# Transformer block with adaptive modulation, attention, gated convolution and convolutional feed-forward

A Trainium2 kernel in Tile, and a series of changes to it. Each change is traced through the code, then its result is given.

The kernel walks a list of weight slots: 60 for `w_in` (0 to 59), 16 for `w_out` (60 to 75), then `w_up` and `w_down`. In iteration `i` ScalarE and VectorE split the weights of slot `i + LA` into `hi` and `lo` around the tasks registered for `i`, then `go` issues the matmuls of slot `i`, and last come the `Ada` tiles in `extra[i]`. Weights arrive on the sync queue through four `raw` tiles, accumulators live in eight PSUM banks of tag `b`, and most intermediates share 52 slots of tag `t2k`. An `Ada` group accumulates either on TensorE in a bank or on VectorE in a `t2k` tile, and is finished by `evac` and then by `cols` or `spread` in later code. The generated semaphores order every reader after its writer, and a slot is reused only when the last reader of its earlier tile is done.

## The inputs

The reference program's inputs, by name, type and shape:

~~~text
x: float32 [1, 256, 2048]
c: float32 [1, 2048]
w_ada: float32 [1, 2048, 12288]
b_ada: float32 [1, 12288]
norm1_g: float32 [1, 2048]
w_in: float32 [1, 2048, 6144]
q_norm_g: float32 [1, 128]
k_norm_g: float32 [1, 128]
conv_w: float32 [1, 3, 1024]
conv_b: float32 [1, 1024]
attn_out_g: float32 [1, 1024]
conv_out_g: float32 [1, 1024]
w_out: float32 [1, 2048, 2048]
norm2_g: float32 [1, 2048]
w_ffn_up: float32 [1, 2048, 11264]
ffn_conv_w: float32 [1, 3, 11264]
ffn_conv_b: float32 [1, 11264]
w_ffn_down: float32 [1, 5632, 2048]
~~~

## The kernel

This version passes the check below.

~~~python
from contextlib import ExitStack
import concourse.bass as bass
import concourse.tile as tile
from concourse import mybir
from concourse.masks import make_identity
from concourse._compat import with_exitstack
F32 = mybir.dt.float32
F32R = mybir.dt.float32r
AF = mybir.ActivationFunctionType
ALU = mybir.AluOpType
AX = mybir.AxisListType
P = 128
D = 2048
S = 256
NK = D // P
ATT = 1024
HD = 128
NH = 8
DFF = 5632
EPS = 1e-6
SCALE = HD ** -0.5
NEG = -1e30
SH1, SC1, G1, SH2, SC2, G2 = range(6)
@with_exitstack
def tile_block(
    ctx: ExitStack,
    tc: tile.TileContext,
    x, c, w_ada, b_ada, norm1_g, w_in, q_norm_g, k_norm_g, conv_w, conv_b,
    attn_out_g, conv_out_g, w_out, norm2_g, w_up, fcw, fcb, w_down, out,
):
    nc = tc.nc
    mm = nc.tensor.matmul
    act = nc.scalar.activation
    V = nc.vector
    const = ctx.enter_context(tc.tile_pool(name="const", bufs=1))
    sb = ctx.enter_context(tc.tile_pool(name="sb", bufs=1))
    ps = ctx.enter_context(tc.tile_pool(name="ps", bufs=1, space=bass.MemoryType.PSUM))
    ctx.enter_context(tc.manual_schedule())
    def bank(name):
        return ps.tile([P, 512], F32, tag="b", bufs=8, name=name)
    def t2k(name, dt=F32):
        return sb.tile([P, 512], dt, tag="t2k", bufs=N_T2K, name=name)
    def t1k(name, dt=F32):
        return sb.tile([P, 256], dt, tag="t1k", bufs=N_T1K, name=name)
    def small(n, name):
        return sb.tile([P, n], F32, tag="small", bufs=16, name=name, padded_shape=[P, 32])
    N_T2K, N_T1K, N_RAW, N_HL = 52, 8, 4, 3
    def rows(name, srcs):
        n = sum(r for _, r in srcs)
        t = const.tile([n, P], F32, name=name)
        at = 0
        for src, r in srcs:
            nc.scalar.dma_start(t[at:at + r, :], src.rearrange("(r p) -> r p", p=P))
            at += r
        return t, n
    vc, _ = rows("vc", [(c[0], 16)])
    ident = const.tile([P, P], F32, name="ident")
    make_identity(nc, ident)
    ones = const.tile([P, P], F32, name="ones")
    nc.vector.memset(ones, 1.0)
    c32 = const.tile([P, P], F32, name="c32")
    nc.vector.memset(c32, 1.0 / 32.0)
    mask = const.tile([P, 384], F32, name="mask")
    nc.gpsimd.memset(mask, 0.0)
    for a in (0, 256):
        nc.gpsimd.affine_select(out=mask[:, a:a + 128], in_=mask[:, a:a + 128],
                                compare_op=ALU.is_ge, fill=NEG, base=0,
                                pattern=[[-1, 128]], channel_multiplier=1)
    def to_cols(v, n, name):
        p = bank("pv_" + name)
        nc.tensor.transpose(p[:, :n], v[:n, :], ident[:n, :n])
        t = const.tile([P, n], F32, name=name)
        V.tensor_copy(t, p[:, :n])
        return t
    def rsqrt_a(ss, n, scale):
        m, t = small(n, "rsm"), small(n, "rst")
        V.tensor_scalar(m, ss, scale, EPS, op0=ALU.mult, op1=ALU.add)
        act(t, m, AF.Sqrt)
        return m, t
    def rsqrt_b(r, m, t):
        V.reciprocal(out=r, in_=t)
        V.scalar_tensor_tensor(out=t, in0=r, scalar=-0.5, in1=r, op0=ALU.mult, op1=ALU.mult)
        V.tensor_tensor(out=t, in0=t, in1=m, op=ALU.mult)
        V.scalar_tensor_tensor(out=r, in0=t, scalar=1.5, in1=r, op0=ALU.add, op1=ALU.mult)
    def rsqrt(r, ss, n, scale):
        rsqrt_b(r, *rsqrt_a(ss, n, scale))
    pending, ready = [], []
    def want(issue):
        pending.append(issue)
    def load_next():
        if pending:
            t = sb.tile([P, 4, 512], F32, tag="raw", bufs=N_RAW, name="raw")
            pending.pop(0)(t)
            ready.append(t)
    def take():
        t = ready.pop(0)
        return t
    def w_load(w, k0, nk, cols):
        def issue(t):
            if len(cols) == 1:
                a, n = cols[0]
                nc.sync.dma_start(
                    t[:, :nk, :n], w[0, k0 * P:(k0 + nk) * P, a:a + n].rearrange("(k p) f -> p k f", p=P))
            else:
                at = 0
                for a, n in cols:
                    nc.sync.dma_start(
                        t[:, :nk, at:at + n],
                        w[0, k0 * P:(k0 + nk) * P, a:a + n].rearrange("(k p) f -> p k f", p=P))
                    at += n
        return issue
    splits, halfway = [], []
    def split_hi(nk):
        t = take()
        hi = sb.tile([P, 4, 512], F32R, tag="hi", bufs=N_HL, name="hi")
        act(hi[:, :nk], t[:, :nk], AF.Copy)
        halfway.append((t, hi, nk))
    def split_lo():
        t, hi, nk = halfway.pop(0)
        lo = sb.tile([P, 4, 512], F32R, tag="lo", bufs=N_HL, name="lo")
        V.tensor_tensor(out=lo[:, :nk], in0=t[:, :nk], in1=hi[:, :nk].bitcast(F32), op=ALU.subtract)
        splits.append((hi, lo))
        load_next()
    csil = const.tile([P, NK], F32, name="csil")
    crep = const.tile([P, NK, 32], F32, name="crep")
    A1 = const.tile([P, NK], F32, name="A1")
    B1 = const.tile([P, NK], F32, name="B1")
    A2 = const.tile([P, NK], F32, name="A2")
    B2 = const.tile([P, NK], F32, name="B2")
    class Ada:
        def __init__(self, part, c0, pe, n=512):
            self.part, self.c0, self.pe, self.n = part, c0, pe, n
            self.rows = 2048 // n
            self.tiles = NK // self.rows
            self.nch = n // P
            self.acc = None
        def want(self, r):
            a = self.part * D + self.c0 * P
            k0 = r * self.rows
            def issue(t):
                nc.sync.dma_start(self.view(t), w_ada[0, k0 * P:(k0 + self.rows) * P, a:a + self.n]
                                  .rearrange("(k p) f -> p k f", p=P))
            return issue
        def view(self, t):
            return t.rearrange("p a b -> p (a b)").rearrange("p (k f) -> p k f", f=self.n)
        def consume(self, r):
            t = self.view(take())
            if self.pe:
                if r == 0:
                    self.acc = bank(f"ada{self.part}_{self.c0}")[:, :self.n]
                for j in range(self.rows):
                    q = 32 * (j % 4)
                    mm(self.acc[q:q + 32, :], crep[:, self.rows * r + j, :], t[:, j, :],
                       start=(r == 0 and j < 4), stop=(r == self.tiles - 1 and j >= self.rows - 4),
                       tile_position=(0, q))
            else:
                if r == 0:
                    self.acc = t2k(f"ada{self.part}_{self.c0}")[:, :self.n]
                for j in range(self.rows):
                    i = self.rows * r + j
                    if i == 0:
                        V.tensor_scalar(self.acc, t[:, j, :], csil[:, i:i + 1], None, op0=ALU.mult)
                    else:
                        V.scalar_tensor_tensor(out=self.acc, in0=t[:, j, :], scalar=csil[:, i:i + 1],
                                               in1=self.acc, op0=ALU.mult, op1=ALU.add)
            load_next()
        def evac(self):
            if self.pe:
                ev = t2k(f"adae{self.part}_{self.c0}")[:, :self.n]
                act(ev, self.acc, AF.Copy)
                self.acc = ev
            if self.part in (G1, G2):
                self.bias = t2k(f"gb{self.part}_{self.c0}")
                a = self.part * D + self.c0 * P
                nc.sync.dma_start(self.bias, b_ada[0:1, a:a + self.n].to_broadcast([P, self.n]))
        def cols(self):
            m = self.nch
            p = bank(f"adac{self.part}_{self.c0}")
            for k in range(m):
                nc.tensor.transpose(p[:, k * P:(k + 1) * P], self.acc[:, k * P:(k + 1) * P], ident)
            z = small(4, "adaz")[:, :m]
            if self.pe:
                V.tensor_reduce(out=z, in_=p[:, :self.n].rearrange("p (k j r) -> p k j r", j=4, r=32)[:, :, :, 0],
                                axis=AX.X, op=ALU.add)
            else:
                for k in range(m):
                    act(self.acc[:, k * P:(k + 1) * P], p[:, k * P:(k + 1) * P], AF.Copy,
                        accum_out=z[:, k:k + 1])
            b = bcol[:, self.part * NK + self.c0:self.part * NK + self.c0 + m]
            s = slice(self.c0, self.c0 + m)
            if self.part in (SH1, SH2):
                V.tensor_tensor(out=(B1 if self.part == SH1 else B2)[:, s], in0=z, in1=b, op=ALU.add)
            else:
                A, g = (A1, g1n) if self.part == SC1 else (A2, g2n)
                V.scalar_tensor_tensor(out=z, in0=z, scalar=1.0, in1=b, op0=ALU.add, op1=ALU.add)
                V.tensor_tensor(out=A[:, s], in0=z, in1=g[:, s], op=ALU.mult)
        def spread(self):
            p = bank(f"adab{self.part}_{self.c0}")
            mm(p, c32 if self.pe else ones, self.acc, start=True, stop=True)
            V.tensor_tensor(out=self.bias, in0=p, in1=self.bias, op=ALU.add)
            gB[self.part, self.c0 // 4] = self.bias
    gB = {}
    slots, tasks, extra = [], {}, {}
    def at(i, f, *a):
        tasks.setdefault(i, []).append((f, a))
    hT = {}
    pacc = {}
    mainp = {}
    QK = ["q0", "k0", "v0", "q1", "k1", "v1"]
    CV = ["c0", "x0", "g0", "c1", "x1", "g1"]
    COL = {"q0": 0, "q1": 1, "k0": 2, "k1": 3, "v0": 4, "v1": 5, "g0": 6, "g1": 7, "c0": 8, "c1": 9,
           "x0": 10, "x1": 11}
    ORDER = QK + CV
    SLICES = [(0, 4), (4, 10), (10, 16)]
    def halves(v):
        return v[:, :256], v[:, 256:]
    def mm_tok(key, hi, lo, kts, nk, first, last, by_t=False):
        if first:
            mainp[key] = [bank(f"m{key}{t}") for t in range(2)]
        order = [(k, t) for t in range(2) for k in range(nk)] if by_t else [(k, t) for k in range(nk) for t in range(2)]
        for k, t in order:
            o = mainp[key][t]
            a, b = (v[:, t * P:(t + 1) * P] for v in kts[k])
            mm(o, a, hi[:, k], start=(first and k == 0), stop=False)
            mm(o, a, lo[:, k], start=False, stop=False)
            mm(o, b, hi[:, k], start=False, stop=(last and k == nk - 1))
    def evac_in(f, si):
        for t in range(2):
            p = mainp[f, si][t]
            if si == 0:
                pacc[f, t] = t2k(f"pa_{f}{t}")
                act(pacc[f, t], p, AF.Copy)
            else:
                V.tensor_tensor(out=pacc[f, t], in0=p, in1=pacc[f, t], op=ALU.add)
    in_last = {}
    for si, (ka, kb) in enumerate(SLICES):
        for f in ORDER:
            n = 4 if kb - ka == 4 else 3
            for k in range(ka, kb, n):
                first, last = k == ka, k + n == kb
                def go(hi, lo, f=f, si=si, k=k, n=n, first=first, last=last):
                    mm_tok((f, si), hi, lo, [halves(hT[k + j]) for j in range(n)], n, first, last)
                slots.append((w_load(w_in, k, n, [(COL[f] * 512, 512)]), n, go))
            at(len(slots), evac_in, f, si)
            if si == 2:
                in_last[f] = len(slots)
    N_IN = len(slots)
    mixT = {}
    x1, x1T = {}, {}
    ss2 = const.tile([P, 4, 2], F32, name="ss2")
    rAC = {}
    def load_x():
        for t in range(2):
            for f in range(4):
                x1[t, f] = t2k(f"x1_{t}{f}")
                nc.sync.dma_start(x1[t, f], x[0, t * P:(t + 1) * P, f * 512:(f + 1) * 512])
    def evac_a(f):
        for t in range(2):
            y = t2k(f"y{f}{t}")
            V.scalar_tensor_tensor(out=y, in0=mainp["A", f][t], scalar=rAC["A"][:, t:t + 1], in1=gB[G1, f],
                                   op0=ALU.mult, op1=ALU.mult)
            V.tensor_tensor(out=x1[t, f], in0=y, in1=x1[t, f], op=ALU.add)
    def evac_c(f):
        for t in range(2):
            y = t2k(f"z{f}{t}")
            V.scalar_tensor_tensor(out=y, in0=mainp["C", f][t], scalar=rAC["C"][:, t:t + 1], in1=gB[G1, f],
                                   op0=ALU.mult, op1=ALU.mult)
            V.tensor_tensor(out=x1[t, f], in0=y, in1=x1[t, f], op=ALU.add)
    def evac_out(f):
        ys = [t2k(f"y{f}{t}") for t in range(2)]
        for t in range(2):
            act(ys[t], mainp["A", f][t], AF.Copy, scale=rAC["A"][:, t:t + 1])
        for t in range(2):
            y = ys[t]
            V.scalar_tensor_tensor(out=y, in0=mainp["C", f][t], scalar=rAC["C"][:, t:t + 1], in1=y,
                                   op0=ALU.mult, op1=ALU.add)
            V.tensor_tensor(out=y, in0=y, in1=gB[G1, f], op=ALU.mult)
            V.tensor_tensor(out=x1[t, f], in0=y, in1=x1[t, f], op=ALU.add)
    def sq_out(f):
        for t in range(2):
            act(t2k("x1s"), x1[t, f], AF.Square, accum_out=ss2[:, f, t:t + 1])
    def tr_out(f):
        for h in range(2):
            p = bank(f"x1t{f}{h}")
            for k in range(2):
                for t in range(2):
                    nc.tensor.transpose(p[:, k * 256 + t * P:k * 256 + (t + 1) * P],
                                        x1[t, f][:, (2 * h + k) * P:(2 * h + k + 1) * P], ident)
            x1T[f * 2 + h] = t2k(f"x1T{f}{h}")
            act(x1T[f * 2 + h], p, AF.Copy)
    def ss_part():
        V.tensor_reduce(out=ss2[:, 3], in_=ss2[:, :3].rearrange("p f t -> p t f"), axis=AX.X, op=ALU.add)
        V.tensor_scalar(ss2[:, 3], ss2[:, 3], 1.0 / D, EPS, op0=ALU.mult, op1=ALU.add)
        act(small(2, "pre"), ss2[:, 3], AF.Sqrt)
    seq = [(g, part, k) for part, k0 in (("A", 0), ("C", 8)) for k in (k0, k0 + 4) for g in (0, 1)]
    seq += [(g, part, k) for g in (2, 3) for part, k0 in (("A", 0), ("C", 8)) for k in (k0, k0 + 4)]
    for n, (f, part, k) in enumerate(seq):
        def go(hi, lo, part=part, f=f, k=k, tf=n == len(seq) - 1):
            mm_tok((part, f), hi, lo, [halves(mixT[k + j]) for j in range(4)], 4, k % 8 == 0, k % 8 == 4, tf)
        slots.append((w_load(w_out, k, 4, [(f * 512, 512)]), 4, go))
        i = len(slots)
        if f < 3 and k == 12:
            at(i, evac_out, f)
            at(i + 1, sq_out, f)
            at(i + 2, tr_out, f)
        elif f == 3 and k == 4:
            at(i, evac_a, f)
            at(i, ss_part)
    N_OUT = len(slots)
    h2T, gT, zp = {}, {}, {}
    rB = const.tile([P, 256], F32, name="rB")
    def norm2():
        m, q, r = small(2, "n2m"), small(2, "n2q"), small(2, "n2r")
        for t in range(2):
            act(t2k("x1s"), x1[t, 3], AF.Square, accum_out=q[:, t:t + 1])
        V.scalar_tensor_tensor(out=m, in0=q, scalar=1.0 / D, in1=ss2[:, 3], op0=ALU.mult, op1=ALU.add)
        act(q, m, AF.Sqrt)
        rsqrt_b(r, m, q)
        d = t1k("n2d")
        for t in range(2):
            V.tensor_scalar(d[:, t * P:(t + 1) * P], ident, r[:, t:t + 1], None, op0=ALU.mult)
        p = bank("n2b")
        mm(p[:, :256], ones, d, start=True, stop=True)
        V.tensor_copy(rB, p[:, :256])
    def h2_chunks(ks):
        ts = {}
        for n in range(len(ks) + 1):
            if n < len(ks):
                k = ks[n]
                xt = x1T[k // 2][:, (k % 2) * 256:(k % 2) * 256 + 256]
                t = ts[k] = t1k("h2f")
                V.scalar_tensor_tensor(out=t, in0=xt, scalar=A2[:, k:k + 1], in1=rB, op0=ALU.mult, op1=ALU.mult)
                h2T[k] = t2k(f"h2_{k}", F32R)
                act(h2T[k][:, :256], t, AF.Identity, bias=B2[:, k:k + 1])
            if n:
                k = ks[n - 1]
                V.scalar_tensor_tensor(out=h2T[k][:, 256:], in0=ts[k], scalar=B2[:, k:k + 1],
                                       in1=h2T[k][:, :256].bitcast(F32), op0=ALU.add, op1=ALU.subtract)
    at(N_OUT, evac_c, 3)
    at(N_OUT, norm2)
    at(N_OUT, h2_chunks, range(8))
    at(N_OUT + 1, tr_out, 3)
    ub, uy = {}, {}
    def up_sum(grp):
        new = grp not in ub
        c = [t2k(f"ub{grp}") for _ in range(2)]
        for ft in range(4):
            act(c[ft // 2][:, (ft % 2) * 256:(ft % 2) * 256 + 256], zp[grp][ft][:, 256:], AF.Copy)
        for ft in range(4):
            d = c[ft // 2][:, (ft % 2) * 256:(ft % 2) * 256 + 256]
            V.tensor_tensor(out=d, in0=zp[grp][ft][:, :256], in1=d, op=ALU.add)
        if new:
            ub[grp] = c
        else:
            for a, b in zip(ub[grp], c):
                V.tensor_tensor(out=a, in0=a, in1=b, op=ALU.add)
        del zp[grp]
    def up_conv(grp):
        uy[grp] = [t2k(f"uy{grp}") for _ in range(2)]
        for w in range(2):
            for j in range(2):
                i = w * 44 + 2 * grp + j
                b, y = (v[w][:, j * 256:(j + 1) * 256] for v in (ub[grp], uy[grp]))
                act(y, b, AF.Identity, bias=fcols[3][:, i:i + 1], scale=fcols[2][:, i:i + 1])
        for w in range(2):
            for j in range(2):
                i = w * 44 + 2 * grp + j
                b, y = (v[w][:, j * 256:(j + 1) * 256] for v in (ub[grp], uy[grp]))
                V.scalar_tensor_tensor(out=y[:, 1:], in0=b[:, :255], scalar=fcols[1][:, i:i + 1], in1=y[:, 1:],
                                       op0=ALU.mult, op1=ALU.add)
                V.scalar_tensor_tensor(out=y[:, 2:], in0=b[:, :254], scalar=fcols[0][:, i:i + 1], in1=y[:, 2:],
                                       op0=ALU.mult, op1=ALU.add)
        del ub[grp]
        act(uy[grp][0], uy[grp][0], AF.Silu)
    def up_gate(grp):
        g, u = uy.pop(grp)
        V.tensor_tensor(out=g, in0=g, in1=u, op=ALU.mult)
        hi, lo = t2k(f"gh{grp}", F32R), t2k(f"gl{grp}", F32R)
        act(hi, g, AF.Copy)
        V.tensor_tensor(out=lo, in0=g, in1=hi.bitcast(F32), op=ALU.subtract)
        for j in range(2):
            gT[2 * grp + j] = (hi[:, j * 256:(j + 1) * 256], lo[:, j * 256:(j + 1) * 256])
    dacc = {}
    def evac_down(seg, f):
        for t in range(2):
            p = mainp["D", seg, f][t]
            if seg == 0:
                dacc[t, f] = t2k(f"da{t}{f}")
                act(dacc[t, f], p, AF.Copy)
            elif seg < len(SEGS) - 1:
                V.tensor_tensor(out=dacc[t, f], in0=p, in1=dacc[t, f], op=ALU.add)
            else:
                y = t2k(f"d{f}{t}")
                V.tensor_tensor(out=y, in0=p, in1=gB[G2, f], op=ALU.mult)
                V.tensor_tensor(out=y, in0=y, in1=x1[t, f], op=ALU.add)
                nc.sync.dma_start(out[0, t * P:(t + 1) * P, f * 512:(f + 1) * 512], y)
    def gate_down(f):
        for t in range(2):
            V.tensor_tensor(out=dacc[t, f], in0=dacc[t, f], in1=gB[G2, f], op=ALU.mult)
            V.tensor_tensor(out=x1[t, f], in0=dacc[t, f], in1=x1[t, f], op=ALU.add)
    SEGS = [(0, 8), (8, 13), (13, 18), (18, 22)]
    for seg, (ga, gb_) in enumerate(SEGS):
        for ks in ([(0, 8), (8, 16)] if seg == 0 else [(0, 16)]):
            if ks == (8, 16):
                UP_2 = len(slots)
            for grp in range(ga, gb_):
                for k in range(ks[0], ks[1], 4):
                    def go(hi, lo, grp=grp, k=k, ks=ks):
                        if k == ks[0]:
                            zp[grp] = [bank(f"z{grp}_{ft}") for ft in range(4)]
                        for j in range(4):
                            xt = h2T[k + j]
                            first, last = k + j == ks[0], k + j == ks[1] - 1
                            for ft in range(4):
                                o = zp[grp][ft]
                                wh, wl = hi[:, j, ft * P:(ft + 1) * P], lo[:, j, ft * P:(ft + 1) * P]
                                if last:
                                    mm(o[:, :256], wl, xt[:, :256], start=False, stop=False)
                                mm(o, wh, xt, start=first, stop=last)
                                if not last:
                                    mm(o[:, :256], wl, xt[:, :256], start=False, stop=False)
                    slots.append((w_load(w_up, k, 4, [(grp * 256, 256), (DFF + grp * 256, 256)]), 4, go))
                at(len(slots), up_sum, grp)
                if ks[1] == 16:
                    d = grp // 2 if seg == 0 else 0
                    at(len(slots) + 1 + d, up_conv, grp)
                    at(len(slots) + 2 + d, up_gate, grp)
        ka, kb = 2 * ga, 2 * gb_
        if seg == len(SEGS) - 1:
            for f in range(4):
                at(len(slots) - 8 + 2 * f, gate_down, f)
        if seg == 1:
            UP_3 = len(slots)
        cuts = {16: (4, 4, 4, 4), 10: (4, 3, 3), 8: (3, 3, 2)}[kb - ka]
        parts = []
        for f in range(0, 4, 2):
            k = ka
            for n in cuts:
                parts += [(f, k, n), (f + 1, k, n)]
                k += n
        for f, k, n in parts:
            def go(hi, lo, seg=seg, f=f, k=k, n=n, ka=ka, kb=kb):
                mm_tok(("D", seg, f), hi, lo, [gT[k + j] for j in range(n)], n, k == ka, k + n == kb)
            slots.append((w_load(w_down, k, n, [(f * 512, 512)]), n, go))
            if k + n == kb:
                at(len(slots), evac_down, seg, f)
    def over(a, b, groups):
        n, total = 0, sum(g.tiles for g in groups)
        for g in groups:
            for r in range(g.tiles):
                s = a + n * (b - a) // total
                extra.setdefault(s, []).append((g, r))
                n += 1
            at(s + 1, g.evac)
            at(s + 2, g.spread if g.part in (G1, G2) else g.cols)
            if g.part in (SH1, SH2):
                ks = range(g.c0, g.c0 + g.nch)
                if g.part == SH1:
                    at(s + 3, h_chunks, ks)
                elif g.c0 >= 8:
                    at(s + 3, h2_chunks, ks)
    ada_init = [Ada(SC1, 0, True), Ada(SH1, 0, True)]
    def h_chunks(ks):
        ts = {}
        for n in range(len(ks) + 1):
            if n < len(ks):
                k = ks[n]
                xt = xnT[k // 2][:, (k % 2) * 256:(k % 2) * 256 + 256]
                t = ts[k] = t1k("hf")
                V.tensor_scalar(t, xt, A1[:, k:k + 1], B1[:, k:k + 1], op0=ALU.mult, op1=ALU.add)
                hT[k] = t2k(f"h{k}", F32R)
                act(hT[k][:, :256], t, AF.Copy)
            if n:
                k = ks[n - 1]
                V.tensor_tensor(out=hT[k][:, 256:], in0=ts[k], in1=hT[k][:, :256].bitcast(F32), op=ALU.subtract)
    over(0, 10, [Ada(SC1, 4, True), Ada(SH1, 4, False), Ada(SC1, 8, True, 256), Ada(SH1, 8, False, 256)])
    over(10, 31, [Ada(SC1, 10, False, 256), Ada(SH1, 10, False, 256), Ada(SC1, 12, False), Ada(SH1, 12, False)])
    over(31, 60, [Ada(G1, 0, False), Ada(G1, 4, True), Ada(G1, 8, True), Ada(G1, 12, True),
                  Ada(SC2, 0, True), Ada(SH2, 0, True)])
    over(60, 73, [Ada(SC2, 4, False), Ada(SH2, 4, False), Ada(SC2, 8, True)])
    over(N_OUT - 2, UP_2 - 4, [Ada(SH2, 8, True), Ada(SC2, 12, True), Ada(SH2, 12, True)])
    over(UP_3, UP_3 + 32, [Ada(G2, 4 * i, False) for i in range(4)])
    ssq = const.tile([P, 32], F32, name="ssq")
    rqk = const.tile([P, 32], F32, name="rqk")
    ssA = const.tile([P, 2], F32, name="ssA")
    def col(which, t, h):
        return (h // 4) * 16 + (0 if which == "q" else 8) + t * 4 + h % 4
    def qk_stat(f):
        which, half = f[0], int(f[1])
        for t in range(2):
            y = t2k("sqj")
            for j in range(4):
                i = col(which, t, 4 * half + j)
                act(y[:, j * P:(j + 1) * P], pacc[f, t][:, j * P:(j + 1) * P], AF.Square,
                    accum_out=ssq[:, i:i + 1])
    def qk_rs(half):
        return ssq[:, 16 * half:16 * half + 16], rqk[:, 16 * half:16 * half + 16]
    rs = {}
    def qk_root(half):
        rs[half] = rsqrt_a(qk_rs(half)[0], 16, 1.0 / HD)
    def qk_norm(half):
        rsqrt_b(qk_rs(half)[1], *rs[half])
        for w in "qk":
            for t in range(2):
                i = col(w, t, 4 * half)
                p3 = pacc[f"{w}{half}", t].rearrange("p (h d) -> p h d", d=HD)
                V.tensor_tensor(out=p3, in0=p3, in1=rqk[:, i:i + 4].unsqueeze(2).to_broadcast([P, 4, HD]),
                                op=ALU.mult)
    att = {}
    def att_t(h):
        p = bank(f"at{h}")
        for i, w in enumerate("qk"):
            for t in range(2):
                nc.tensor.transpose(p[:, i * 256 + t * P:i * 256 + (t + 1) * P],
                                    pacc[f"{w}{h // 4}", t][:, (h % 4) * P:(h % 4 + 1) * P], ident)
        qT, kT = t1k("qT"), t1k("kT")
        act(qT, p[:, :256], AF.Copy, scale=gq)
        V.tensor_scalar(kT, p[:, 256:], gk, None, op0=ALU.mult)
        att[h] = [qT, kT]
    def att_s(h):
        qT, kT = att[h]
        p = bank(f"as{h}")
        mm(p[:, :128], qT[:, :128], kT[:, :128], start=True, stop=True)
        mm(p[:, 128:384], qT[:, 128:], kT, start=True, stop=True)
        s = t2k("s")[:, :384]
        V.tensor_tensor(out=s, in0=p[:, :384], in1=mask, op=ALU.add)
        m, z = small(2, "m"), small(2, "z")
        V.reduce_max(out=m[:, 0:1], in_=s[:, :128], axis=AX.X)
        V.reduce_max(out=m[:, 1:2], in_=s[:, 128:], axis=AX.X)
        V.tensor_scalar(m, m, -SCALE, None, op0=ALU.mult)
        act(s[:, :128], s[:, :128], AF.Exp, bias=m[:, 0:1], scale=SCALE, accum_out=z[:, 0:1])
        act(s[:, 128:], s[:, 128:], AF.Exp, bias=m[:, 1:2], scale=SCALE, accum_out=z[:, 1:2])
        att[h] = s, z
    def att_n(h):
        s, z = att[h]
        r = small(2, "r")
        V.reciprocal(out=r, in_=z)
        V.tensor_scalar(s[:, :128], s[:, :128], r[:, 0:1], None, op0=ALU.mult)
        V.tensor_scalar(s[:, 128:], s[:, 128:], r[:, 1:2], None, op0=ALU.mult)
        att[h] = s
    def att_p(h):
        s = att[h]
        p = bank(f"ap{h}")
        for j in range(3):
            nc.tensor.transpose(p[:, j * P:(j + 1) * P], s[:, j * P:(j + 1) * P], ident)
        pt = t2k("pt")[:, :384]
        act(pt, p[:, :384], AF.Copy)
        att[h] = pt
    def mix_tile(k, src, gcol):
        mixT[k] = t2k(f"mix{k}", F32R)
        act(mixT[k][:, :256], src, AF.Copy, scale=gcol)
        q = t1k("sq")
        act(q, src, AF.Square)
        V.scalar_tensor_tensor(out=mixT[k][:, 256:], in0=src, scalar=gcol,
                               in1=mixT[k][:, :256].bitcast(F32), op0=ALU.mult, op1=ALU.subtract)
        return q
    def att_o(h):
        pt = att[h]
        p = bank(f"ao{h}")
        v = [pacc[f"v{h // 4}", t][:, (h % 4) * P:(h % 4 + 1) * P] for t in range(2)]
        mm(p[:, :256], v[0], pt[:, :256], start=True, stop=False)
        mm(p[:, 128:256], v[1], pt[:, 256:], start=False, stop=True)
        att[h] = (p, mix_tile(h, p[:, :256], gA[:, h:h + 1]))
    def att_q(h):
        p, q = att.pop(h)
        for t in range(2):
            mm(p[:, 256 + t:257 + t], q[:, t * P:(t + 1) * P], ones[:, 0:1], start=True, stop=True)
        if h == 0:
            V.tensor_copy(ssA, p[:, 256:258])
        else:
            V.tensor_tensor(out=ssA, in0=p[:, 256:258], in1=ssA, op=ALU.add)
    def out_norm(w, s):
        r = const.tile([P, 2], F32, name="r" + w)
        rsqrt(r, s, 2, 1.0 / ATT)
        rAC[w] = r
    for half in range(2):
        for w in "qk":
            at(in_last[f"{w}{half}"], qk_stat, f"{w}{half}")
        at(in_last[f"k{half}"] + 1, qk_root, half)
        at(in_last[f"k{half}"] + 2, qk_norm, half)
        s0 = in_last[f"v{half}"] + 2
        for j in range(4):
            h = 4 * half + j
            for i, f in enumerate((att_t, att_s, att_n, att_p, att_o, att_q)):
                at(s0 + 3 * j // 2 + i, f, h)
    at(s0 + 10, out_norm, "A", ssA)
    ssC = const.tile([P, 2], F32, name="ssC")
    cv, cq = {}, {}
    def conv_p(half):
        for t in range(2):
            a, b = pacc[f"c{half}", t], pacc[f"x{half}", t]
            V.tensor_tensor(out=a, in0=a, in1=b, op=ALU.mult)
    def tr_tok(f, h):
        p = bank(f"tr{f}{h}")
        for k in range(2):
            for t in range(2):
                nc.tensor.transpose(p[:, k * 256 + t * P:k * 256 + (t + 1) * P],
                                    pacc[f, t][:, (2 * h + k) * P:(2 * h + k + 1) * P], ident)
        return p
    def conv_c(half, h):
        p = tr_tok(f"c{half}", h)
        for k in range(2):
            i = 4 * half + 2 * h + k
            s = p[:, k * 256:(k + 1) * 256]
            y = t1k("cv")
            act(y, s, AF.Identity, bias=cb[:, i:i + 1], scale=cw[2][:, i:i + 1])
            V.scalar_tensor_tensor(out=y[:, 1:], in0=s[:, :255], scalar=cw[1][:, i:i + 1], in1=y[:, 1:],
                                   op0=ALU.mult, op1=ALU.add)
            V.scalar_tensor_tensor(out=y[:, 2:], in0=s[:, :254], scalar=cw[0][:, i:i + 1], in1=y[:, 2:],
                                   op0=ALU.mult, op1=ALU.add)
            cv[i] = y
    def conv_g(half, h):
        p = tr_tok(f"g{half}", h)
        for k in range(2):
            y = cv[4 * half + 2 * h + k]
            V.tensor_tensor(out=y, in0=p[:, k * 256:(k + 1) * 256], in1=y, op=ALU.mult)
    def conv_m(half, h):
        for k in range(2):
            i = 4 * half + 2 * h + k
            cq[i] = mix_tile(8 + i, cv.pop(i), gC[:, i:i + 1])
    def conv_q(half):
        p = bank(f"cq{half}")
        for j in range(4):
            q = cq.pop(4 * half + j)
            for t in range(2):
                mm(p[:, t * 4 + j:t * 4 + j + 1], q[:, t * P:(t + 1) * P], ones[:, 0:1], start=True, stop=True)
        r = small(2, "cqs")
        V.tensor_reduce(out=r, in_=p[:, :8].rearrange("p (t j) -> p t j", t=2), axis=AX.X, op=ALU.add)
        if half == 0:
            V.tensor_copy(ssC, r)
        else:
            V.tensor_tensor(out=ssC, in0=r, in1=ssC, op=ALU.add)
    for half in range(2):
        s = in_last[f"x{half}"]
        at(s, conv_p, half)
        at(s + 1, conv_c, half, 0)
        at(s + 2, conv_c, half, 1)
        s = in_last[f"g{half}"]
        at(s + 1, conv_g, half, 0)
        at(s + 2, conv_g, half, 1)
        at(s + 2, conv_m, half, 0)
        at(s + 3, conv_m, half, 1)
        at(s + 4, conv_q, half)
    at(N_IN + 5, out_norm, "C", ssC)
    at(N_IN + 2, load_x)
    LA = 2
    consume = []
    steps = [("a", g, r) for g in ada_init for r in range(g.tiles)]
    consume += steps[:-1] + [("w", 0), steps[-1], ("w", 1)]
    for i in range(len(slots)):
        if i + LA < len(slots):
            consume.append(("w", i + LA))
        consume += [("a", g, r) for g, r in extra.get(i, [])]
    for e in consume:
        want(slots[e[1]][0] if e[0] == "w" else e[1].want(e[2]))
    load_next()
    load_next()
    xr = []
    for t in range(2):
        r = sb.tile([P, 4, 512], F32, tag="hi", bufs=N_HL, name="xr").rearrange("p a b -> p (a b)")
        nc.sync.dma_start(r, x[0, t * P:(t + 1) * P, :])
        xr.append(r)
    load_next()
    load_next()
    ccol = to_cols(vc, 16, "ccol")
    act(csil, ccol, AF.Silu)
    v1, n1 = rows("v1", [(norm1_g[0], 16), (norm2_g[0], 16), (conv_w[0, 0], 8), (conv_w[0, 1], 8),
                         (conv_w[0, 2], 8), (conv_b[0], 8), (attn_out_g[0], 8), (conv_out_g[0], 8),
                         (q_norm_g[0], 1), (k_norm_g[0], 1)])
    v2, n2 = rows("v2", [(b_ada[0], 96)])
    V.tensor_copy(crep, csil.unsqueeze(2).to_broadcast([P, NK, 32]))
    for _, g, r in steps[:4]:
        g.consume(r)
    v1c = to_cols(v1, n1, "v1c")
    bcol = to_cols(v2, n2, "bcol")
    g1n, g2n = v1c[:, 0:16], v1c[:, 16:32]
    cw = [v1c[:, 32 + 8 * k:40 + 8 * k] for k in range(3)]
    cb, gA, gC = v1c[:, 56:64], v1c[:, 64:72], v1c[:, 72:80]
    gq, gk = v1c[:, 80:81], v1c[:, 81:82]
    s = small(8, "n1s")
    junk = [t2k("j1") for _ in range(4)]
    for t in range(2):
        for j in range(4):
            act(junk[j], xr[t][:, j * 512:(j + 1) * 512], AF.Square, accum_out=s[:, 4 * t + j:4 * t + j + 1])
    s2 = small(2, "n1t")
    V.tensor_reduce(out=s2, in_=s.rearrange("p (t j) -> p t j", t=2), axis=AX.X, op=ALU.add)
    r1 = small(2, "n1r")
    rsqrt(r1, s2, 2, 1.0 / D)
    for t in range(2):
        V.tensor_scalar(xr[t], xr[t], r1[:, t:t + 1], None, op0=ALU.mult)
    for _, g, r in steps[4:6]:
        g.consume(r)
    xnT = {}
    for j in range(8):
        p = bank(f"xn{j}")
        for k in range(2):
            for t in range(2):
                nc.tensor.transpose(p[:, k * 256 + t * P:k * 256 + (t + 1) * P],
                                    xr[t][:, (2 * j + k) * P:(2 * j + k + 1) * P], ident)
        xnT[j] = t2k(f"xnT{j}")
        act(xnT[j], p, AF.Copy)
    for _, g, r in steps[6:-1]:
        g.consume(r)
    split_hi(slots[0][1])
    split_lo()
    steps[-1][1].consume(steps[-1][2])
    for g in ada_init:
        g.evac()
    for g in ada_init:
        g.cols()
    h_chunks(range(4))
    split_hi(slots[1][1])
    split_lo()
    vf = [rows(f"vf{k}", [(src, 88)])[0] for k, src in
          enumerate((fcw[0, 0], fcw[0, 1], fcw[0, 2], fcb[0]))]
    fcols = []
    def ffn_cols():
        for k, v in enumerate(vf):
            fcols.append(to_cols(v, 88, f"fc{k}"))
    at(6, ffn_cols)
    for i in range(len(slots)):
        if i + LA < len(slots):
            split_hi(slots[i + LA][1])
        for f, a in tasks.pop(i, []):
            f(*a)
        if i + LA < len(slots):
            split_lo()
        hi, lo = splits.pop(0)
        slots[i][2](hi, lo)
        for g, r in extra.get(i, []):
            g.consume(r)
    for i in sorted(tasks):
        for f, a in tasks[i]:
            f(*a)
_INS = ['x', 'c', 'w_ada', 'b_ada', 'norm1_g', 'w_in', 'q_norm_g', 'k_norm_g', 'conv_w', 'conv_b',
        'attn_out_g', 'conv_out_g', 'w_out', 'norm2_g', 'w_ffn_up', 'ffn_conv_w', 'ffn_conv_b',
        'w_ffn_down']
_OUTS = [((1, 256, 2048), 'float32')]
def kernel(**inputs):
    import numpy as _np
    import concourse.bacc as _bacc
    import concourse.tile as _tile
    from concourse import mybir as _mybir
    from concourse.bass_utils import run_bass_kernel_spmd as _run
    nc = _bacc.Bacc("TRN2", target_bir_lowering=False, num_devices=1)
    arrays, args = {}, []
    for name in _INS:
        a = _np.ascontiguousarray(inputs[name])
        arrays[f"in_{name}_dram"] = a
        args.append(nc.dram_tensor(f"in_{name}_dram", a.shape, _mybir.dt.from_np(a.dtype), kind="ExternalInput").ap())
    for i, (shape, dtype) in enumerate(_OUTS):
        dt = _mybir.dt.from_np(_np.dtype(dtype))
        args.append(nc.dram_tensor(f"out_{i}_dram", shape, dt, kind="ExternalOutput").ap())
    with _tile.TileContext(nc) as tc:
        tile_block(tc, *args)
    r = _run(nc, [arrays], core_ids=[0])
    got = tuple(r.results[0][f"out_{i}_dram"] for i in range(len(_OUTS)))
    return got[0]
~~~

## The check

Each version is built for the chip and then run in the instruction-level simulator with its race detector on. The run must end, and the outputs must be finite and agree with the reference within bounds. A version can fail by a data race (a PSUM bank conflict among them), a semaphore race, a deadlock, NaN or inf, wrong values, a read of memory that it has not written, or a refusal by the build. The simulator fills memory that was never written with NaN and refuses most reads of bytes that still belong to an earlier tile. Tile gives a tile its slot at its first write; tiles of one tag take their slots in the order in which the code first writes them, while other ready work may be reordered; a deadlock over slots is found when the kernel is built.

## Change 1, to the kernel above

~~~diff
--- before.py
+++ after.py
@@ -408,17 +408,19 @@
                     def go(hi, lo, grp=grp, k=k, ks=ks):
                         if k == ks[0]:
                             zp[grp] = [bank(f"z{grp}_{ft}") for ft in range(4)]
-                        for j in range(4):
+                        order = [(j, ft) for ft in range(4) for j in range(4)]
+                        if grp == 0:
+                            order.sort()
+                        for j, ft in order:
                             xt = h2T[k + j]
                             first, last = k + j == ks[0], k + j == ks[1] - 1
-                            for ft in range(4):
-                                o = zp[grp][ft]
-                                wh, wl = hi[:, j, ft * P:(ft + 1) * P], lo[:, j, ft * P:(ft + 1) * P]
-                                if last:
-                                    mm(o[:, :256], wl, xt[:, :256], start=False, stop=False)
-                                mm(o, wh, xt, start=first, stop=last)
-                                if not last:
-                                    mm(o[:, :256], wl, xt[:, :256], start=False, stop=False)
+                            o = zp[grp][ft]
+                            wh, wl = hi[:, j, ft * P:(ft + 1) * P], lo[:, j, ft * P:(ft + 1) * P]
+                            if last:
+                                mm(o[:, :256], wl, xt[:, :256], start=False, stop=False)
+                            mm(o, wh, xt, start=first, stop=last)
+                            if not last:
+                                mm(o[:, :256], wl, xt[:, :256], start=False, stop=False)
                     slots.append((w_load(w_up, k, 4, [(grp * 256, 256), (DFF + grp * 256, 256)]), 4, go))
                 at(len(slots), up_sum, grp)
                 if ks[1] == 16:
~~~

The `w_up` matmuls of every group except group 0 now run with the `ft` loop outside the `j` loop, while group 0 sorts back to the earlier order. Two things are to be checked: whether each `zp[grp][ft]` bank still sees its `start` matmul first and its `stop` matmul last, and whether the four `zp` banks can be first written in the new order without a deadlock over tag `b`.

In `order = [(j, ft) for ft in range(4) for j in range(4)]` every `ft` meets `j` = 0, 1, 2, 3 in turn. For one bank `first` is true only at chunk `ks[0]`, and `last` only at `j` = 3 of the pass's final slot, where the `wl` product is issued before `mm(o, wh, xt, start=first, stop=last)`. The start matmul covers all 512 columns, so each `wl` product into `o[:, :256]` adds to it. A `zp` tile is 512 fp32, one 2 KiB bank. The Trainium skill's page "PSUM — Partial Sum Buffer" confines a start matmul's clearing to its own bank, so opening `ft` 1 after `ft` 0 has four chunks leaves those sums alone. Start is first and stop is last in all four banks.

The first writes fall at `j` = 0 for `ft` 0, 1, 2, 3 in either loop order, and `go` writes no other `b` tile. `up_sum(grp)`, the last reader of a group's four banks, runs in the tasks before the next group's `go`. From group 1 on, once the earlier tasks have read out their banks, four new banks stand beside at most one `Ada` accumulator and one `cols` or `spread` bank: six of eight, and no bank waits for later code.

Verdict: it passes the check.

Result: the version passed the check.

## Change 2, to the kernel above

~~~diff
--- before.py
+++ after.py
@@ -266,12 +266,14 @@
             V.scalar_tensor_tensor(out=y, in0=mainp["C", f][t], scalar=rAC["C"][:, t:t + 1], in1=gB[G1, f],
                                    op0=ALU.mult, op1=ALU.mult)
             V.tensor_tensor(out=x1[t, f], in0=y, in1=x1[t, f], op=ALU.add)
+    ya = {}
+    def hold_a(f):
+        for t in range(2):
+            ya[t, f] = t2k(f"y{f}{t}")
+            act(ya[t, f], mainp["A", f][t], AF.Copy, scale=rAC["A"][:, t:t + 1])
     def evac_out(f):
-        ys = [t2k(f"y{f}{t}") for t in range(2)]
-        for t in range(2):
-            act(ys[t], mainp["A", f][t], AF.Copy, scale=rAC["A"][:, t:t + 1])
-        for t in range(2):
-            y = ys[t]
+        for t in range(2):
+            y = ya[t, f]
             V.scalar_tensor_tensor(out=y, in0=mainp["C", f][t], scalar=rAC["C"][:, t:t + 1], in1=y,
                                    op0=ALU.mult, op1=ALU.add)
             V.tensor_tensor(out=y, in0=y, in1=gB[G1, f], op=ALU.mult)
@@ -299,7 +301,9 @@
             mm_tok((part, f), hi, lo, [halves(mixT[k + j]) for j in range(4)], 4, k % 8 == 0, k % 8 == 4, tf)
         slots.append((w_load(w_out, k, 4, [(f * 512, 512)]), 4, go))
         i = len(slots)
-        if f < 3 and k == 12:
+        if f < 3 and k == 4:
+            at(i, hold_a, f)
+        elif f < 3 and k == 12:
             at(i, evac_out, f)
             at(i + 1, sq_out, f)
             at(i + 2, tr_out, f)
@@ -444,13 +448,17 @@
             slots.append((w_load(w_down, k, n, [(f * 512, 512)]), n, go))
             if k + n == kb:
                 at(len(slots), evac_down, seg, f)
-    def over(a, b, groups):
+    def over(a, b, groups, weave=False):
         n, total = 0, sum(g.tiles for g in groups)
-        for g in groups:
-            for r in range(g.tiles):
-                s = a + n * (b - a) // total
-                extra.setdefault(s, []).append((g, r))
-                n += 1
+        todo = [(r / g.tiles, i, g, r) for i, g in enumerate(groups) for r in range(g.tiles)]
+        if weave:
+            todo.sort(key=lambda e: e[:2])
+        for _, i, g, r in todo:
+            s = a + n * (b - a) // total
+            extra.setdefault(s, []).append((g, r))
+            n += 1
+            if r < g.tiles - 1:
+                continue
             at(s + 1, g.evac)
             at(s + 2, g.spread if g.part in (G1, G2) else g.cols)
             if g.part in (SH1, SH2):
@@ -475,9 +483,9 @@
                 V.tensor_tensor(out=hT[k][:, 256:], in0=ts[k], in1=hT[k][:, :256].bitcast(F32), op=ALU.subtract)
     over(0, 10, [Ada(SC1, 4, True), Ada(SH1, 4, False), Ada(SC1, 8, True, 256), Ada(SH1, 8, False, 256)])
     over(10, 31, [Ada(SC1, 10, False, 256), Ada(SH1, 10, False, 256), Ada(SC1, 12, False), Ada(SH1, 12, False)])
-    over(31, 60, [Ada(G1, 0, False), Ada(G1, 4, True), Ada(G1, 8, True), Ada(G1, 12, True),
-                  Ada(SC2, 0, True), Ada(SH2, 0, True)])
-    over(60, 73, [Ada(SC2, 4, False), Ada(SH2, 4, False), Ada(SC2, 8, True)])
+    over(31, 36, [Ada(G1, 0, False), Ada(G1, 4, True)], True)
+    over(36, 60, [Ada(G1, 8, True), Ada(G1, 12, True), Ada(SC2, 0, True), Ada(SH2, 0, True), Ada(SC2, 4, True)])
+    over(60, 73, [Ada(SH2, 4, False), Ada(SC2, 8, True)], True)
     over(N_OUT - 2, UP_2 - 4, [Ada(SH2, 8, True), Ada(SC2, 12, True), Ada(SH2, 12, True)])
     over(UP_3, UP_3 + 32, [Ada(G2, 4 * i, False) for i in range(4)])
     ssq = const.tile([P, 32], F32, name="ssq")
@@ -642,7 +650,7 @@
         at(s + 3, conv_m, half, 1)
         at(s + 4, conv_q, half)
     at(N_IN + 5, out_norm, "C", ssC)
-    at(N_IN + 2, load_x)
+    at(58, load_x)
     LA = 2
     consume = []
     steps = [("a", g, r) for g in ada_init for r in range(g.tiles)]
~~~

`hold_a` now copies `mainp["A", f]` out early for `evac_out`, `over` can interleave groups, the Ada groups are rearranged, and `load_x` moves to slot 58. Two things are to be checked: whether the `t2k` slots that the `x1` tiles take at slot 58 are released without needing work behind those loads, and whether the `b` banks cover `mainp` and the woven `Ada` accumulators in slots 60 to 73.

`load_x` is the last task of slot 58 and puts eight `x1` loads on the sync queue ahead of later weights. The `t2k` tiles that still have readers to come are `hT[10]` to `hT[15]` (6), `pacc` of `c1` and `g1` (4), `mixT[0]` to `mixT[11]` (12) and the four `gB` tiles of `G1`: 26. Five more, the `v1` pair, the `pacc` pair of `x1` and head 7's `pt`, have their last readers in `att_o(7)` and `conv_p(1)`, earlier in the same tasks. That is 31 of 52, so eight slots are there without any work behind the loads.

The woven tiles of `over(60, 73, ...)` fall at 60, 61, 63, 64, 66, 68, 69 and 71. `Ada(SC2, 8, True)` therefore holds one bank from slot 61 to its `evac` at 72. `A` 0 and `A` 1 open at 60 and 61, and their sums end in slots 62 and 63.

`hold_a(0)` and `hold_a(1)` read them out in the tasks of 63 and 64, before `C` 0 opens at 64 and `C` 1 at 65. At 65 the live banks are two, two and the accumulator: five. The peak is six at slot 62, where `conv_g` adds one bank to `A` 0, `A` 1 and the accumulator.

Verdict: it passes the check.

Result: the version passed the check.

## Change 3, on top of change 1

~~~diff
--- before.py
+++ after.py
@@ -446,13 +446,17 @@
             slots.append((w_load(w_down, k, n, [(f * 512, 512)]), n, go))
             if k + n == kb:
                 at(len(slots), evac_down, seg, f)
-    def over(a, b, groups):
+    def over(a, b, groups, weave=False):
         n, total = 0, sum(g.tiles for g in groups)
-        for g in groups:
-            for r in range(g.tiles):
-                s = a + n * (b - a) // total
-                extra.setdefault(s, []).append((g, r))
-                n += 1
+        todo = [(r / g.tiles, i, g, r) for i, g in enumerate(groups) for r in range(g.tiles)]
+        if weave:
+            todo.sort(key=lambda e: e[:2])
+        for _, i, g, r in todo:
+            s = a + n * (b - a) // total
+            extra.setdefault(s, []).append((g, r))
+            n += 1
+            if r < g.tiles - 1:
+                continue
             at(s + 1, g.evac)
             at(s + 2, g.spread if g.part in (G1, G2) else g.cols)
             if g.part in (SH1, SH2):
@@ -477,9 +481,9 @@
                 V.tensor_tensor(out=hT[k][:, 256:], in0=ts[k], in1=hT[k][:, :256].bitcast(F32), op=ALU.subtract)
     over(0, 10, [Ada(SC1, 4, True), Ada(SH1, 4, False), Ada(SC1, 8, True, 256), Ada(SH1, 8, False, 256)])
     over(10, 31, [Ada(SC1, 10, False, 256), Ada(SH1, 10, False, 256), Ada(SC1, 12, False), Ada(SH1, 12, False)])
-    over(31, 60, [Ada(G1, 0, False), Ada(G1, 4, True), Ada(G1, 8, True), Ada(G1, 12, True),
-                  Ada(SC2, 0, True), Ada(SH2, 0, True)])
-    over(60, 73, [Ada(SC2, 4, False), Ada(SH2, 4, False), Ada(SC2, 8, True)])
+    over(31, 36, [Ada(G1, 0, False), Ada(G1, 4, True)], True)
+    over(36, 60, [Ada(G1, 8, True), Ada(G1, 12, True), Ada(SC2, 0, True), Ada(SH2, 0, True), Ada(SC2, 4, True)])
+    over(60, 73, [Ada(SH2, 4, False), Ada(SC2, 8, True)], True)
     over(N_OUT - 2, UP_2 - 4, [Ada(SH2, 8, True), Ada(SC2, 12, True), Ada(SH2, 12, True)])
     over(UP_3, UP_3 + 32, [Ada(G2, 4 * i, False) for i in range(4)])
     ssq = const.tile([P, 32], F32, name="ssq")
@@ -644,7 +648,7 @@
         at(s + 3, conv_m, half, 1)
         at(s + 4, conv_q, half)
     at(N_IN + 5, out_norm, "C", ssC)
-    at(N_IN + 2, load_x)
+    at(55, load_x)
     LA = 2
     consume = []
     steps = [("a", g, r) for g in ada_init for r in range(g.tiles)]
~~~

`over` gains an interleaving option, the Ada groups over slots 31 to 73 are rearranged, and `load_x` moves to slot 55. Two things are to be checked: whether the eight `b` banks cover `mainp["A", f]`, `mainp["C", f]` and the `Ada` accumulator live before `evac_out(0)`, and whether the `x1` tiles obtain `t2k` slots at slot 55 without waiting on work behind their loads.

The woven `over(60, 73, [Ada(SH2, 4, False), Ada(SC2, 8, True)], True)` places its eight tiles at 60, 61, 63, 64, 66, 68, 69 and 71, alternating groups. `SC2` takes its bank after slot 61's `go` and gives it up in `evac` at 72. `A` 0 opens two banks at 60, `A` 1 two at 61, `C` 0 two at 64: seven held. At 65 the first bank of `C` 1 is the eighth, and `mm_tok` finds none for `t` = 1.

`A` 0 and `C` 0 are read only in `evac_out(0)` at 67, `A` 1 and `C` 1 at 68. `C` 0 ends in slot 66, behind slot 65 on TensorE. The ScalarE copies of `A` 0 stand behind `split_hi` for slot 68, issued at `i` = 66. Its `hi` tile needs one of three slots, held for 65, 66 and 67, and slot 65's matmuls free the first. The Trainium skill's page "PSUM — Partial Sum Buffer" calls ScalarE's queue strict FIFO. So slot 65 waits for `evac_out(0)`, which waits for slot 65.

At slot 55, 29 `t2k` tiles have later readers; eight `x1` tiles make 37 of 52. The banks alone deadlock the build.

Verdict: it deadlocks.

Result: the version deadlocked.

~~~text
DeadlockException: Deadlock detected!
Tile m('C', 1)1_3349 (needed by I-3353, InstMatmult from kernel.py::224) is waiting for a slot of tag 'b' of pool 'ps' (bufs=8); all of that tag's slots are held by ada4_8_3183, m('A', 0)0_3111, m('A', 0)1_3112, m('A', 1)0_3157, m('A', 1)1_3158, m('C', 0)0_3301, m('C', 0)1_3302, m('C', 1)0_3348.
Tile hi_3374 (needed by I-3375, InstActivation from kernel.py::116) is waiting for a slot of tag 'hi' (without tag= or offset=, a tile's tag is its name) of pool 'sb' (bufs=3); all of that tag's slots are held by hi_3237, hi_3283, hi_3333.
Tile raw_3378 (needed by I-3379, InstDMACopy from kernel.py::141) is waiting for a slot of tag 'raw' (without tag= or offset=, a tile's tag is its name) of pool 'sb' (bufs=4); all of that tag's slots are held by raw_3281, raw_3299, raw_3331, raw_3346.
[cut]
~~~

## Change 4, on top of change 2

~~~diff
--- before.py
+++ after.py
@@ -412,17 +412,19 @@
                     def go(hi, lo, grp=grp, k=k, ks=ks):
                         if k == ks[0]:
                             zp[grp] = [bank(f"z{grp}_{ft}") for ft in range(4)]
-                        for j in range(4):
+                        order = [(j, ft) for ft in range(4) for j in range(4)]
+                        if grp == 0:
+                            order.sort()
+                        for j, ft in order:
                             xt = h2T[k + j]
                             first, last = k + j == ks[0], k + j == ks[1] - 1
-                            for ft in range(4):
-                                o = zp[grp][ft]
-                                wh, wl = hi[:, j, ft * P:(ft + 1) * P], lo[:, j, ft * P:(ft + 1) * P]
-                                if last:
-                                    mm(o[:, :256], wl, xt[:, :256], start=False, stop=False)
-                                mm(o, wh, xt, start=first, stop=last)
-                                if not last:
-                                    mm(o[:, :256], wl, xt[:, :256], start=False, stop=False)
+                            o = zp[grp][ft]
+                            wh, wl = hi[:, j, ft * P:(ft + 1) * P], lo[:, j, ft * P:(ft + 1) * P]
+                            if last:
+                                mm(o[:, :256], wl, xt[:, :256], start=False, stop=False)
+                            mm(o, wh, xt, start=first, stop=last)
+                            if not last:
+                                mm(o[:, :256], wl, xt[:, :256], start=False, stop=False)
                     slots.append((w_load(w_up, k, 4, [(grp * 256, 256), (DFF + grp * 256, 256)]), 4, go))
                 at(len(slots), up_sum, grp)
                 if ks[1] == 16:
@@ -650,7 +652,7 @@
         at(s + 3, conv_m, half, 1)
         at(s + 4, conv_q, half)
     at(N_IN + 5, out_norm, "C", ssC)
-    at(58, load_x)
+    at(N_IN + 2, load_x)
     LA = 2
     consume = []
     steps = [("a", g, r) for g in ada_init for r in range(g.tiles)]
~~~

The `w_up` matmuls of all groups but group 0 now run with `ft` outside `j`, and `load_x` moves from slot 58 to `N_IN + 2`. Two things are to be checked: whether each `zp[grp][ft]` bank still accumulates from its `start` matmul through its `stop` matmul, and whether the `x1` and `ya` tiles obtain `t2k` slots in their new first-write order without a deadlock.

For `grp` 1 and up, `order` lists `ft` 0 with `j` 0 to 3, then `ft` 1, and so on; `order.sort()` puts `j` outside for group 0. Inside any one bank `j` rises in both orders, and successive slots bring `k` in steps of four. `first` is true at `k + j == ks[0]` alone. At `k + j == ks[1] - 1` the `wl` product precedes the `wh` matmul that carries `stop`. Each of the four banks is its own 512-column tile, so it accumulates from start through stop, and the first writes stay in the order `ft` 0, 1, 2, 3.

`N_IN + 2` is slot 62, and `load_x` is its last task. By then `hT` was last read in slot 59, `c1` by `conv_c` at 60 and `g1` by `conv_g` earlier in slot 62. Later readers remain for `mixT[0]` to `mixT[13]` (14), four `gB` tiles and the `SH2` accumulator of chunk 4 (1): 19.

With the `g1` pair still draining and eight `x1` tiles that is 29 of 52. `hold_a` at 63 and 64 adds four `ya` tiles and `conv_m` two `mixT` tiles. No first write waits for later code, and `evac_out(0)` at 67 finds both inputs.

Verdict: it passes the check.

Result: the version passed the check.

## Change 5, on top of change 4

~~~diff
--- before.py
+++ after.py
@@ -485,9 +485,9 @@
                 V.tensor_tensor(out=hT[k][:, 256:], in0=ts[k], in1=hT[k][:, :256].bitcast(F32), op=ALU.subtract)
     over(0, 10, [Ada(SC1, 4, True), Ada(SH1, 4, False), Ada(SC1, 8, True, 256), Ada(SH1, 8, False, 256)])
     over(10, 31, [Ada(SC1, 10, False, 256), Ada(SH1, 10, False, 256), Ada(SC1, 12, False), Ada(SH1, 12, False)])
-    over(31, 36, [Ada(G1, 0, False), Ada(G1, 4, True)], True)
-    over(36, 60, [Ada(G1, 8, True), Ada(G1, 12, True), Ada(SC2, 0, True), Ada(SH2, 0, True), Ada(SC2, 4, True)])
-    over(60, 73, [Ada(SH2, 4, False), Ada(SC2, 8, True)], True)
+    over(31, 60, [Ada(G1, 0, False), Ada(G1, 4, True), Ada(G1, 8, True), Ada(G1, 12, True),
+                  Ada(SC2, 0, True), Ada(SH2, 0, True)])
+    over(60, 73, [Ada(SC2, 4, False), Ada(SH2, 4, False), Ada(SC2, 8, True)])
     over(N_OUT - 2, UP_2 - 4, [Ada(SH2, 8, True), Ada(SC2, 12, True), Ada(SH2, 12, True)])
     over(UP_3, UP_3 + 32, [Ada(G2, 4 * i, False) for i in range(4)])
     ssq = const.tile([P, 32], F32, name="ssq")
@@ -652,7 +652,7 @@
         at(s + 3, conv_m, half, 1)
         at(s + 4, conv_q, half)
     at(N_IN + 5, out_norm, "C", ssC)
-    at(N_IN + 2, load_x)
+    at(58, load_x)
     LA = 2
     consume = []
     steps = [("a", g, r) for g in ada_init for r in range(g.tiles)]
~~~

The Ada groups over slots 31 to 73 return to their sequential lists, with `SC2` at chunk 4 accumulated on the Vector engine, and `load_x` moves to slot 58. Two things are to be checked: whether the `x1` tiles obtain `t2k` slots at slot 58 without waiting on work behind their loads, and whether the `b` banks cover `mainp` and the `cols` and `Ada` banks in slots 60 to 73.

`over(31, 60, ...)` spreads 24 tiles, and the four `G1` groups run `spread` at 36, 41, 46 and 51. `SH2` at chunk 0 accumulates in a bank up to slot 58 and takes a `t2k` tile only in `evac` at 59. When `load_x` ends the tasks of slot 58, later readers remain for six `hT` tiles, four `pacc` tiles (`c1`, `g1`), twelve `mixT` tiles and four `gB` tiles: 26. Five more, the `v1` and `x1` pairs of `pacc` and head 7's `pt`, are last read by earlier tasks of that slot. So 31 of 52 are taken, and eight `x1` tiles fit without waiting on work behind them.

In `over(60, 73, ...)` the twelve tiles fall at 60 to 71, one per slot. `SC2` and `SH2` at chunk 4 accumulate in `t2k` tiles; the bank of `Ada(SC2, 8, True)` opens only at 68.

`hold_a` reads out `A` 0 at 63 and `A` 1 at 64. At 65 the live banks are `C` 0 (2), the `cols` bank (1) and `C` 1 (2): five. `evac_out` empties the `C` pairs at 67 and 68. At 69 there are `A` 2 (2), the accumulator (1), a `cols` bank (1) and `tr_out(0)` (2): six of eight.

Verdict: it passes the check.

Result: the version passed the check.

## Change 6, on top of change 4

~~~diff
--- before.py
+++ after.py
@@ -266,14 +266,12 @@
             V.scalar_tensor_tensor(out=y, in0=mainp["C", f][t], scalar=rAC["C"][:, t:t + 1], in1=gB[G1, f],
                                    op0=ALU.mult, op1=ALU.mult)
             V.tensor_tensor(out=x1[t, f], in0=y, in1=x1[t, f], op=ALU.add)
-    ya = {}
-    def hold_a(f):
-        for t in range(2):
-            ya[t, f] = t2k(f"y{f}{t}")
-            act(ya[t, f], mainp["A", f][t], AF.Copy, scale=rAC["A"][:, t:t + 1])
     def evac_out(f):
-        for t in range(2):
-            y = ya[t, f]
+        ys = [t2k(f"y{f}{t}") for t in range(2)]
+        for t in range(2):
+            act(ys[t], mainp["A", f][t], AF.Copy, scale=rAC["A"][:, t:t + 1])
+        for t in range(2):
+            y = ys[t]
             V.scalar_tensor_tensor(out=y, in0=mainp["C", f][t], scalar=rAC["C"][:, t:t + 1], in1=y,
                                    op0=ALU.mult, op1=ALU.add)
             V.tensor_tensor(out=y, in0=y, in1=gB[G1, f], op=ALU.mult)
@@ -301,9 +299,7 @@
             mm_tok((part, f), hi, lo, [halves(mixT[k + j]) for j in range(4)], 4, k % 8 == 0, k % 8 == 4, tf)
         slots.append((w_load(w_out, k, 4, [(f * 512, 512)]), 4, go))
         i = len(slots)
-        if f < 3 and k == 4:
-            at(i, hold_a, f)
-        elif f < 3 and k == 12:
+        if f < 3 and k == 12:
             at(i, evac_out, f)
             at(i + 1, sq_out, f)
             at(i + 2, tr_out, f)
@@ -485,9 +481,9 @@
                 V.tensor_tensor(out=hT[k][:, 256:], in0=ts[k], in1=hT[k][:, :256].bitcast(F32), op=ALU.subtract)
     over(0, 10, [Ada(SC1, 4, True), Ada(SH1, 4, False), Ada(SC1, 8, True, 256), Ada(SH1, 8, False, 256)])
     over(10, 31, [Ada(SC1, 10, False, 256), Ada(SH1, 10, False, 256), Ada(SC1, 12, False), Ada(SH1, 12, False)])
-    over(31, 36, [Ada(G1, 0, False), Ada(G1, 4, True)], True)
+    over(31, 36, [Ada(G1, 0, False), Ada(G1, 4, True)])
     over(36, 60, [Ada(G1, 8, True), Ada(G1, 12, True), Ada(SC2, 0, True), Ada(SH2, 0, True), Ada(SC2, 4, True)])
-    over(60, 73, [Ada(SH2, 4, False), Ada(SC2, 8, True)], True)
+    over(60, 73, [Ada(SH2, 4, False), Ada(SC2, 8, True)])
     over(N_OUT - 2, UP_2 - 4, [Ada(SH2, 8, True), Ada(SC2, 12, True), Ada(SH2, 12, True)])
     over(UP_3, UP_3 + 32, [Ada(G2, 4 * i, False) for i in range(4)])
     ssq = const.tile([P, 32], F32, name="ssq")
~~~

`hold_a` is removed, so `evac_out` again copies `mainp["A", f]` itself, and the two woven `over` calls now run their groups one after another. Two things are to be checked: whether the `b` banks cover both `mainp` pairs together with the `cols` bank and `Ada` accumulator used before `evac_out(0)`, and whether the `ys` and `x1` tiles obtain `t2k` slots in first-write order without a deadlock.

Without weaving, `over(60, 73, [Ada(SH2, 4, False), Ada(SC2, 8, True)])` puts the four `SH2` tiles at 60, 61, 63 and 64, so `evac` lands at 65 and `cols` at 66. `A` 0 opens two banks at slot 60, `A` 1 two at 61, `C` 0 two at 64, `C` 1 two at 65. With `hold_a` gone their first readers are `evac_out(0)` at 67 and `evac_out(1)` at 68. After slot 65 all eight banks are held, and `p = bank(f"adac{self.part}_{self.c0}")` in the tasks of 66 needs a ninth.

Its transposes stand before slot 66's `go` on TensorE, and that `go` holds the last matmuls of `C` 0. `A` 0 is complete, but its copies in `evac_out(0)` follow the four `accum_out` activations of `cols` on ScalarE, which read the missing bank. The Trainium skill's page "PSUM — Partial Sum Buffer" gives ScalarE a strict FIFO. `A` 1 and `C` 1 come later still. `cols` waits for `evac_out(0)`, and `evac_out(0)` waits for `cols`.

For `t2k`, `load_x` at 62 brings the count to 29 of 52, and `ys` adds two at 67. Those slots suffice; the banks deadlock.

Verdict: it deadlocks.

Result: the version deadlocked.

~~~text
DeadlockException: Deadlock detected!
Tile adac3_4_3375 (needed by I-3376, InstMatmult from kernel.py::180) is waiting for a slot of tag 'b' of pool 'ps' (bufs=8); all of that tag's slots are held by m('A', 0)0_3095, m('A', 0)1_3096, m('A', 1)0_3141, m('A', 1)1_3142, m('C', 0)0_3300, m('C', 0)1_3301, m('C', 1)0_3347, m('C', 1)1_3348.
Tile raw_3388 (needed by I-3389, InstDMACopy from kernel.py::141) is waiting for a slot of tag 'raw' (without tag= or offset=, a tile's tag is its name) of pool 'sb' (bufs=4); all of that tag's slots are held by raw_3280, raw_3298, raw_3330, raw_3345.
If the tiles on a line above must be live at the same time, raise bufs= for their tag or give some of them another tag.
  line 760, in kernel: with _tile.TileContext(nc) as tc:
~~~
